# A change to a kernel

A Trainium2 kernel in Tile. Each change is traced through the code before it is run; then its result is given, and at the end why.

## The inputs

From the reference program:

~~~python
D_MODEL = 1024
BATCH = 1
SEQ = 2048
DEPTH = 1
HEAD_DIM = 64
A_HEADS = D_MODEL // 128
B_HEADS = D_MODEL // 256
C_HEADS = D_MODEL // 256
A_DIM = A_HEADS * HEAD_DIM
B_DIM = B_HEADS * HEAD_DIM
C_DIM = C_HEADS * HEAD_DIM
D_MIX = A_DIM + B_DIM + C_DIM
IN_SPLITS = (A_DIM, A_DIM, A_DIM, A_HEADS, 2 * B_DIM, B_DIM, B_HEADS, B_HEADS, B_DIM, C_DIM, C_DIM, C_DIM, C_DIM)
IN_WIDTH = 3 * A_DIM + A_HEADS + 4 * B_DIM + 2 * B_HEADS + 4 * C_DIM
Q_BLOCK = 128
MLSTM_CHUNK = 64
HGRN_CHUNK = 16
MLSTM_CONV = 4
FFN_CONV = 3
D_FF = ((8 * D_MODEL // 3 + 255) // 256) * 256
EPS = 1e-6
kernel_name = "hymba_fox_mlstm_hgrn2_trunk"
_drawn_inputs = setup_inputs
def setup_inputs(seed: int = 0) -> dict:
    key = jax.random.key(seed)
    ks = jax.random.split(key, 16)
    f32 = jnp.float32
    nrm = lambda k, shape, s: jax.random.normal(k, shape, f32) * s
    gate_offsets = jnp.concatenate([
        jnp.zeros((3 * A_DIM,), f32), jnp.linspace(1.0, 4.0, A_HEADS, dtype=f32),
        jnp.zeros((3 * B_DIM + B_HEADS,), f32), jnp.linspace(3.0, 6.0, B_HEADS, dtype=f32),
        jnp.zeros((B_DIM + 4 * C_DIM,), f32)])
    return {
        "x": nrm(ks[0], (BATCH, SEQ, D_MODEL), 1.0),
        "lb_logits": nrm(ks[1], (DEPTH, C_DIM), 0.5),
        "norm_mix_g": 1.0 + nrm(ks[2], (DEPTH, D_MODEL), 0.02),
        "w_in": nrm(ks[3], (DEPTH, D_MODEL, IN_WIDTH), D_MODEL ** -0.5),
        "b_in": nrm(ks[4], (DEPTH, IN_WIDTH), 0.02) + gate_offsets,
        "a_q_g": 1.0 + nrm(ks[5], (DEPTH, HEAD_DIM), 0.02),
        "a_k_g": 1.0 + nrm(ks[6], (DEPTH, HEAD_DIM), 0.02),
        "b_conv_w": nrm(ks[7], (DEPTH, MLSTM_CONV, 2 * B_DIM), MLSTM_CONV ** -0.5),
        "out_g": 1.0 + nrm(ks[8], (DEPTH, D_MIX), 0.02),
        "w_out": nrm(ks[9], (DEPTH, D_MIX, D_MODEL), D_MIX ** -0.5),
        "norm_ffn_g": 1.0 + nrm(ks[10], (DEPTH, D_MODEL), 0.02),
        "w_up": nrm(ks[11], (DEPTH, D_MODEL, 2 * D_FF), D_MODEL ** -0.5),
        "ffn_conv_w": nrm(ks[12], (DEPTH, FFN_CONV, 2 * D_FF), FFN_CONV ** -0.5),
        "ffn_conv_b": nrm(ks[13], (DEPTH, 2 * D_FF), 0.02),
        "w_down": nrm(ks[14], (DEPTH, D_FF, D_MODEL), D_FF ** -0.5),
    }
def setup_inputs(seed=0):
    import zlib
    import numpy as np
    out = dict(_drawn_inputs(seed))
    spreads = {}
    factors = {'a_q_g': 5.271, 'a_k_g': 5.204, 'out_g': 4.353, 'norm_ffn_g': 4.767, 'ffn_conv_b': 4.729}
    for name, (base, spread) in spreads.items():
        noise = np.random.default_rng([zlib.crc32(name.encode()), seed]).standard_normal(out[name].shape)
        drawn = base * np.exp(spread * noise) if base else spread * noise
        out[name] = __import__('jax').numpy.asarray(drawn.astype(out[name].dtype))
    for name, factor in factors.items():
        out[name] = (out[name] * factor).astype(out[name].dtype)
    return out
~~~

## The kernel

This version passes the check below. Parts that the changes do not touch are left out, as marked.

~~~python
from contextlib import ExitStack
import numpy as np
import concourse.bass as bass
import concourse.tile as tile
from concourse import mybir
from concourse._compat import with_exitstack
F32 = mybir.dt.float32
F32R = mybir.dt.float32r
BF16 = mybir.dt.bfloat16
U8 = mybir.dt.uint8
I32 = mybir.dt.int32
AF = mybir.ActivationFunctionType
ALU = mybir.AluOpType
AX = mybir.AxisListType
PSUM = bass.MemoryType.PSUM
DRAM = bass.MemoryType.DRAM
P = 128
T = 2048
D = 1024
DT = D // P
HD = 64
AH = 8
BH = 4
CH = 4
DFF = 2816
NP = DFF // P
BLK = 512
NBLK = T // BLK
HALF = 1024
EPS = 1e-6
NEG = -1e30
SB, PVB, PFB, SKEW, VB = 2, 1, 4, 2, 2
RZ, RA = 1.8, 2
LEAD0, LEAD = 6, 20
OFF_AQ, OFF_AK, OFF_AV, OFF_AF = 0, 512, 1024, 1536
OFF_BQK, OFF_BV, OFF_BI, OFF_BF, OFF_BO = 1544, 2056, 2312, 2316, 2320
OFF_CQ, OFF_CF, OFF_CI, OFF_CG = 2576, 2832, 3088, 3344
def shape_consts():
    i = np.arange(P)
    ident = np.eye(P, dtype=np.float32)
    mnat = np.where(i[None, :] > i[:, None], np.float32(NEG), np.float32(0)).astype(np.float32)
    mtr = np.where(i[None, :] < i[:, None], np.float32(NEG), np.float32(0)).astype(np.float32)
    s, t = i[:, None], i[None, :]
    masks = []
    h = 1
    while h < P:
        masks.append((s // (2 * h) == t // (2 * h)) & ((s // h) % 2 == 0) & ((t // h) % 2 == 1))
        h *= 2
    cmask = np.stack(masks, 0).astype(np.float32)
    selm = np.zeros((2 * BH, BH, P), np.float32)
    sel2 = np.zeros((BH, 2, P), np.float32)
    for h in range(BH):
        selm[BH + h, h, :] = 1.0
        sel2[h, h // 2, (h % 2) * HD : (h % 2 + 1) * HD] = 1.0
    return {
        "ident": ident,
        "mnat": mnat,
        "mtr": mtr,
        "cmask": cmask,
        "selm": selm,
        "sel2": sel2,
    }
class K:
    def __init__(self, ctx, tc, a, out):
        self.ctx, self.tc, self.nc, self.a, self.out = ctx, tc, tc.nc, a, out
        self.n = 0
    def nm(self, s):
        self.n += 1
        return f"{s}_{self.n}"
    def t(self, pool, shape, dt=F32, tag=None, bufs=None):
        kw = {} if bufs is None else {"bufs": bufs}
        return pool.tile(list(shape), dt, tag=tag, name=self.nm(tag), **kw)
def rms_scale(k, pool, out, ss, n, epsf, tag):
    nc = k.nc
    shp = list(ss.shape)
    ms = k.t(pool, shp, tag=tag + "m")
    h = k.t(pool, shp, tag=tag + "h")
    u = k.t(pool, shp, tag=tag + "u")
    nc.vector.tensor_scalar(out=ms, in0=ss, scalar1=1.0 / n, scalar2=EPS * epsf, op0=ALU.mult, op1=ALU.add)
    nc.vector.tensor_scalar(out=h, in0=ms, scalar1=-0.5, scalar2=None, op0=ALU.mult)
    nc.vector.tensor_scalar(
        out=out.bitcast(I32), in0=ms.bitcast(I32), scalar1=-0.5, scalar2=float(0x5F3759DF), op0=ALU.mult, op1=ALU.add
    )
    for _ in range(3):
        nc.vector.tensor_tensor(u, out, out, op=ALU.mult)
        nc.vector.tensor_tensor(u, u, h, op=ALU.mult)
        nc.vector.scalar_tensor_tensor(out, u, 1.5, out, op0=ALU.add, op1=ALU.mult)
def norm_to_T(k, pool, psum, ptag, x, gb, hi, lo, tok, xn=None):
    nc = k.nc
    ss = k.t(pool, [P, 1], tag="nss")
    if xn is None:
        xn = k.t(pool, [P, D], tag="xn")
        junk = xn
    else:
        junk = k.t(pool, [P, D], BF16, tag="z", bufs=3)
    nc.scalar.activation(junk, x, AF.Square, accum_out=ss)
    rstd = k.t(pool, [P, 1], tag="nrs")
    rms_scale(k, pool, rstd, ss, D, 1.0, "n")
    nc.vector.scalar_tensor_tensor(xn, x, rstd, gb, op0=ALU.mult, op1=ALU.mult)
    for q in range(2):
        ps = k.t(psum, [P, 4, P], tag=ptag, bufs=2)
        for j in range(4):
            dt = 4 * q + j
            nc.tensor.transpose(ps[:, j, :], xn[:, dt * P : (dt + 1) * P], k.ident)
        h = hi[:, 4 * q : 4 * q + 4, tok : tok + P]
        nc.scalar.activation(h, ps, AF.Copy)
        nc.vector.tensor_tensor(lo[:, 4 * q : 4 * q + 4, tok : tok + P], ps, h.bitcast(F32), op=ALU.subtract)
def load_split(k, wp, src, tag="w", n=2):
    nc = k.nc
    width = src.shape[1]
    hi = k.t(wp, [P, DT, width], F32R, tag=tag + "hi")
    lo = k.t(wp, [P, DT, width], F32R, tag=tag + "lo")
    for q in range(0, DT, n):
        raw = k.t(wp, [P, n, width], tag=tag + "raw")
        nc.sync.dma_start(raw, src[q * P : (q + n) * P, :].rearrange("(dt p) c -> p dt c", p=P))
        h = hi[:, q : q + n, :]
        nc.scalar.activation(h, raw, AF.Copy)
        nc.gpsimd.tensor_tensor(lo[:, q : q + n, :], raw, h.bitcast(F32), op=ALU.subtract)
    return hi, lo
def mm3(nc, out, lhs, rhs, n, lsl, rsl):
    for i in range(n):
        for j, (a, b) in enumerate(((0, 0), (0, 1), (1, 0))):
            nc.tensor.matmul(out, lsl(lhs[a], i), rsl(rhs[b], i), start=(i == 0 and j == 0), stop=(i == n - 1 and j == 2))
def z_norm(k, hf, pz, wp, psum, spare=()):
    hts = []
    for b in range(2):
        hi = k.t(pz, [P, DT, BLK], F32R, tag="hhi")
        lo = k.t(pz, [P, DT, BLK], F32R, tag="hlo")
        for tt in range(4):
            t0 = hf * HALF + b * BLK + tt * P
            xp, tag, bufs = ((wp, "wraw", 2), *spare)[(4 * b + tt) % (1 + len(spare))]
            x = k.t(xp, [P, D], tag=tag, bufs=bufs)
            k.nc.sync.dma_start(x, k.a["x"][0, t0 : t0 + P, :])
            norm_to_T(k, pz, psum, "t", x, k.gmix, hi, lo, tt * P, xn=x)
        hts.append((hi, lo))
    return hts
def z_groups(k, hf, hts, pz, wp, psum):
    nc = k.nc
    w_in, b_in = k.a["w_in"][0], k.a["b_in"][0]
    def nat_mm(ps, w, b, tt):
        mm3(nc, ps, hts[b], w, DT, lambda x, i: x[:, i, tt * P : (tt + 1) * P], lambda x, i: x[:, i, :])
    def ct_group(off, dst, r0, c):
        w = load_split(k, wp, w_in[:, off : off + 256], n=4)
        for b in range(2):
            for ct in range(2):
                ps = k.t(psum, [P, BLK], tag="w")
                mm3(nc, ps, w, hts[b], DT, lambda x, i: x[:, i, ct * P : (ct + 1) * P], lambda x, i: x[:, i, :])
                st = k.t(pz, [P, BLK], tag="z", bufs=3)
                nc.scalar.activation(st, ps, AF.Identity, bias=k.col[:, c + ct : c + ct + 1])
                t0 = hf * HALF + b * BLK
                nc.sync.dma_start(dst[r0 + ct * P : r0 + (ct + 1) * P, t0 : t0 + BLK], st)
                yield ct == 1
# ... lines 153 to 230 left out
    for i in order:
        for end in groups[i]:
            yield
            if end:
                break
def qk_norm_T(k, pz, psum, z, kind, g, t0):
    nc = k.nc
    hi = k.t(pz, [P, 2, 2 * P], F32R, tag="h", bufs=3)
# ... lines 239 to 245 left out
    nc.gpsimd.tensor_tensor(z8, z8, rstd.unsqueeze(2).broadcast_to([P, 8, HD]), op=ALU.mult)
    gcol = k.gq if kind == "q" else k.gk
    dhi, dlo = (k.s_qh, k.s_ql) if kind == "q" else (k.s_kh, k.s_kl)
    ps = k.t(psum, [P, 2, 2 * P], tag="t", bufs=2)
# ... lines 250 to 257 left out
    nc.scalar.activation(hi, ps, AF.Copy, scale=gcol)
    nc.vector.scalar_tensor_tensor(lo, ps, gcol, hi.bitcast(F32), op0=ALU.mult, op1=ALU.subtract)
    for dst, src in ((dhi, hi), (dlo, lo)):
# ... lines 261 to 263 left out
def log_sigmoid(k, lf, z):
    nc = k.nc
    n = z.shape[0]
    nc.vector.scalar_tensor_tensor(lf, z, -1.0, z, op0=ALU.mult, op1=ALU.max)
    nc.scalar.activation(lf, lf, AF.Tanh, scale=0.5)
    nc.scalar.activation(lf, lf, AF.Ln, scale=0.5, bias=k.half[0:n])
    nc.vector.scalar_tensor_tensor(lf, z, 0.0, lf, op0=ALU.min, op1=ALU.add)
def gates_a(k, pz, pr, blk):
    nc = k.nc
    A = slice(0, AH)
    def g(n, dt=F32):
        return k.t(pz, [P, BLK], dt, tag=f"g{n}", bufs=1)
    z, lf, cs, fc, fl = g(0), g(1), g(2), g(3, F32R), g(4, F32R)
# ... lines 277 to 285 left out
def gates_b(k, pz, pr, blk):
    nc = k.nc
    G, F = slice(0, 4), slice(32, 36)
    def g(n, dt=F32):
        return k.t(pz, [P, BLK], dt, tag=f"g{n}", bufs=1)
    def ch4(x):
        return x.rearrange("p (c l) -> p c l", l=P)
# ... lines 293 to 325 left out
def phase_b(k, blk, pb, psum):
    nc = k.nc
    t0 = blk * BLK
# ... lines 329 to 372 left out
        cs = slice(c * P, (c + 1) * P)
# ... lines 374 to 390 left out
        ps = [k.t(psum, [P, 2, P], tag="b") for _ in range(2)]
# ... lines 392 to 443 left out
    finish_heads(k, pb, num, r, gate, 1.0, t0, 512)
def finish_heads(k, pb, num, r, gate, epsf, t0, col):
    nc = k.nc
    sq = k.t(pb, [P, 16, HD], tag="p4", bufs=2)
    nc.scalar.activation(sq, num, AF.Square)
    ss = k.t(pb, [P, 16], tag="f_ss")
    nc.vector.tensor_reduce(ss, sq, axis=AX.X, op=ALU.add)
    if r is not None:
        nc.vector.tensor_tensor(ss, ss, r, op=ALU.mult)
        nc.vector.tensor_tensor(ss, ss, r, op=ALU.mult)
    s = k.t(pb, [P, 16], tag="f_s")
    rms_scale(k, pb, s, ss, HD, epsf, "f")
    if r is not None:
        nc.vector.tensor_tensor(s, s, r, op=ALU.mult)
    nc.vector.tensor_tensor(sq, num, s.unsqueeze(2).broadcast_to([P, 16, HD]), op=ALU.mult)
    nc.gpsimd.tensor_tensor(sq, sq, gate.rearrange("p c (h d) -> p (c h) d", d=HD), op=ALU.mult)
    nc.sync.dma_start(
        k.s_y[t0 // BLK][:, col : col + 256].rearrange("(tt p) c -> p tt c", p=P),
        sq.rearrange("p (c h) d -> p c (h d)", h=4),
    )
def phase_c(k, blk, pb, psum):
    nc = k.nc
    t0 = blk * BLK
    v = k.t(pb, [P, 4, 256], tag="v", bufs=VB)
    nc.sync.dma_start(v, k.s_n[t0 : t0 + BLK, 512:768].rearrange("(tt p) c -> p tt c", p=P))
    oc = k.t(pb, [P, 4, 2, 2, HD], tag="nd")
    for j in range(2):
        zq = k.t(pb, [P, BLK], tag="ld", bufs=2)
        nc.sync.dma_start(zq, k.s_c[j * P : (j + 1) * P, t0 : t0 + BLK])
        th = k.t(pb, [P, BLK], tag="ld", bufs=2)
        nc.sync.dma_start(th, k.s_c[256 + j * P : 256 + (j + 1) * P, t0 : t0 + BLK])
        nc.scalar.activation(th, th, AF.Tanh, scale=0.5)
        kk = k.t(pb, [P, BLK], tag="c", bufs=4)
        nc.vector.tensor_scalar(
            out=kk, in0=th, scalar1=k.lbn[:, j : j + 1], scalar2=k.lbb[:, j : j + 1], op0=ALU.mult, op1=ALU.add
        )
        tot = k.t(pb, [P, BLK], tag="c", bufs=4)
        nc.vector.tensor_scalar(
            out=tot, in0=th, scalar1=k.lbb[:, j : j + 1], scalar2=k.lba[:, j : j + 1], op0=ALU.mult, op1=ALU.add
        )
        q = k.t(pb, [P, BLK], tag="c", bufs=4)
        nc.scalar.activation(q, zq, AF.Tanh, scale=0.5)
        nc.vector.scalar_tensor_tensor(q, q, 1.0, zq, op0=ALU.add, op1=ALU.mult)
        att = [k.t(pb, [P, 4, P], tag="att", bufs=2) for i in range(2)]
        def level(lv):
            for i in range(2):
                r = slice(i * HD, (i + 1) * HD)
                ps = k.t(psum, [P, 4, P], tag="b")
                for c in range(4):
                    cs = slice(c * P, (c + 1) * P)
                    nc.tensor.matmul(ps[:, c, :], kk[r, cs], q[r, cs], start=True, stop=True)
                if lv < 0:
                    nc.vector.tensor_tensor(att[i], ps, k.cdiag.unsqueeze(1).broadcast_to([P, 4, P]), op=ALU.mult)
                else:
                    nc.vector.copy_predicated(att[i], k.cmask[:, lv, :].unsqueeze(1).broadcast_to([P, 4, P]), ps)
        level(-1)
        yield
        nc.vector.tensor_tensor(q, q, tot, op=ALU.mult)
        h, lv = 1, 0
        while h < P:
            level(lv)
            yield
            nb = BLK // (2 * h)
            t2 = tot.rearrange("p (n two) -> p n two", two=2)
            q3 = q.rearrange("p (n two h) -> p n two h", two=2, h=h)
            k3 = kk.rearrange("p (n two h) -> p n two h", two=2, h=h)
            nc.vector.tensor_tensor(
                q3[:, :, 1, :], q3[:, :, 1, :], t2[:, :, 0:1].broadcast_to([P, nb, h]), op=ALU.mult
            )
            nc.vector.tensor_tensor(
                k3[:, :, 0, :], k3[:, :, 0, :], t2[:, :, 1:2].broadcast_to([P, nb, h]), op=ALU.mult
            )
            nt = k.t(pb, [P, nb], tag=f"c_t{1 + lv % 2}")
            nc.vector.tensor_tensor(nt, t2[:, :, 0], t2[:, :, 1], op=ALU.mult)
            tot = nt
            h *= 2
            lv += 1
        for c in range(4):
            yield
            cs = slice(c * P, (c + 1) * P)
            po = [k.t(psum, [P, HD], tag="b") for _ in range(2)]
            for i in range(2):
                vh = v[:, c, (2 * j + i) * HD : (2 * j + i + 1) * HD]
                nc.tensor.matmul(po[i], att[i][:, c, :], vh, start=True, stop=False)
            for i in range(2):
                r = slice(i * HD, (i + 1) * HD)
                nc.tensor.matmul(po[i], q[r, cs], k.cstate[r, j, :], start=False, stop=True)
            for i in range(2):
                nc.scalar.activation(oc[:, c, j, i], po[i], AF.Copy)
            pk = k.t(psum, [P, P], tag="b")
            nc.tensor.transpose(pk, kk[:, cs], k.ident)
            kn = k.t(pb, [P, P], tag="c_kn")
            nc.scalar.activation(kn, pk, AF.Copy)
            pu = k.t(psum, [P, P], tag="b")
            nc.tensor.matmul(pu, kn, v[:, c, j * P : (j + 1) * P], start=True, stop=True)
            for i in range(2):
                r = slice(i * HD, (i + 1) * HD)
                nc.vector.scalar_tensor_tensor(
                    k.cstate[r, j, :],
# ... lines 543 to 548 left out
    gate = k.t(pb, [P, 4, 256], tag="p4", bufs=2)
    for c in range(0, 4, 2):
        gz = k.t(pb, [P, 2, 256], tag="ld", bufs=2)
        gc = gate[:, c : c + 2, :]
        nc.sync.dma_start(gz, k.s_n[t0 + c * P : t0 + (c + 2) * P, 768:1024].rearrange("(tt p) c -> p tt c", p=P))
        nc.scalar.activation(gc, gz, AF.Tanh, scale=0.5)
        nc.vector.scalar_tensor_tensor(gc, gc, 1.0, gz, op0=ALU.add, op1=ALU.mult)
    nc.gpsimd.tensor_tensor(gate, gate, k.gbc[:, 256:512].unsqueeze(1).broadcast_to([P, 4, 256]), op=ALU.mult)
    finish_heads(k, pb, oc.rearrange("p c j i d -> p (c j i) d"), None, gate, 4.0, t0, 768)
def att_prep(k, h, pa, psum, st):
    nc = k.nc
    r = slice(h * HD, (h + 1) * HD)
    QA, KA, QB, KB = (k.t(pa, [P, T], F32R, tag=t) for t in ("QA", "KA", "QB", "KB"))
    V = k.t(pa, [P, 16, 130], F32R, tag="V")
    st.update(QA=QA, KA=KA, QB=QB, KB=KB, V=V, h=h, o=None)
    def ld(dst, src):
        nc.sync.dma_start(dst.bitcast(F32), src)
    ld(QB[0:64], k.s_qh[r])
    ld(KB[0:64], k.s_kh[r])
    ld(QB[64:66], k.s_one[0:2])
    ld(KB[64:66], k.s_fc[h])
    ld(KB[66:67], k.s_one[2:3])
    ld(QA[0:64], k.s_qh[r])
    ld(QA[64:128], k.s_ql[r])
    ld(KA[0:64], k.s_kl[r])
    ld(KA[64:128], k.s_kh[r])
    ld(V, k.s_v[:, h, :].rearrange("(jt p) c -> p jt c", p=P))
    for qb in range(4):
        mx = k.t(pa, [P, 4, 4], tag="mx")
        if qb < 3:
            nc.vector.memset(mx, NEG)
        for i in range(4):
            q0 = qb * BLK + i * P
            for kb in range(qb + 1):
                last = kb == qb
                n = P * (i + 1) if last else BLK
                nn = max(n, 256)
                ps = k.t(psum, [P, BLK], tag="m", bufs=2)
                nc.tensor.matmul(
                    ps[:, 0:nn], QB[0:66, q0 : q0 + P], KB[0:66, kb * BLK : kb * BLK + nn], start=True, stop=not last
                )
                if last:
                    nc.tensor.matmul(ps[:, n - P : n], k.identb, k.mnat, start=False, stop=True)
                nc.vector.tensor_reduce(mx[:, i, kb : kb + 1], ps[:, 0:n], axis=AX.X, op=ALU.max)
                if i < 3 or not last:
                    yield
        m4 = k.t(pa, [P, 4], tag="m4")
        nc.vector.tensor_reduce(m4, mx, axis=AX.X, op=ALU.max)
        pm = k.t(psum, [4, P], tag="m", bufs=2)
        nc.tensor.transpose(pm, m4, k.ident)
        mr = k.t(pa, [4, P], F32R, tag="mr")
        nc.vector.tensor_copy(mr, pm)
        nc.sync.dma_start(
            QB[66:67, qb * BLK : (qb + 1) * BLK].bitcast(F32).rearrange("o (i q) -> o i q", q=P), mr.bitcast(F32)
        )
        yield
def att_scores(k, st, pa, psum, qb, j):
    nc = k.nc
    QA, KA, QB, KB = (st[x] for x in ("QA", "KA", "QB", "KB"))
    js = slice(j * P, (j + 1) * P)
    d = max(j - 4 * qb, 0)
    c0 = min(d * P, 256)
    q0 = d * P
    qs = slice(qb * BLK + c0, (qb + 1) * BLK)
    ps = k.t(psum, [P, BLK], tag="s", bufs=SB)
    nc.tensor.matmul(ps[:, c0:], KB[0:67, js], QB[0:67, qs], start=True, stop=False)
    nc.tensor.matmul(ps[:, c0:], KA[:, js], QA[:, qs], start=False, stop=j < 4 * qb)
    if j >= 4 * qb:
        nc.tensor.matmul(ps[:, q0 : q0 + P], k.identb, k.mtr, start=False, stop=d < 3)
        if d == 3:
            nc.tensor.matmul(ps[:, c0:q0], k.identb, k.allneg, start=False, stop=True)
    pf = k.t(pa, [P, BLK], tag="pf", bufs=PFB)
    nc.scalar.activation(pf[:, c0:], ps[:, c0:], AF.Exp)
    ph = k.t(pa, [P, BLK], F32R, tag="ph", bufs=PFB)
    if j % 2:
        nc.vector.tensor_copy(ph[:, c0:], pf[:, c0:])
    else:
        nc.scalar.activation(ph[:, c0:], pf[:, c0:], AF.Copy)
    pl = k.t(pa, [P, BLK], F32R, tag="pl", bufs=PFB)
    eng = nc.vector if j % 3 == 2 else nc.gpsimd
    eng.tensor_tensor(pl[:, c0:], pf[:, c0:], ph[:, c0:].bitcast(F32), op=ALU.subtract)
    return c0, ph, pl
def att_values(k, st, pa, psum, qb, j, c0, ph, pl):
    nc = k.nc
    V = st["V"]
    if j == 0:
        st["po"] = k.t(psum, [65, BLK], tag="pv", bufs=PVB)
        if qb == 0:
            st["o"] = k.t(pa, [P, 16, 65], tag="ao")
    po, o = st["po"], st["o"]
    nj = 4 * qb + 4
    nc.tensor.matmul(po[:, c0:], V[:, j, 0:65], ph[:, c0:], start=j == 0, stop=False)
    nc.tensor.matmul(po[0:64, c0:], V[:, j, 65:129], ph[:, c0:], start=False, stop=False)
    nc.tensor.matmul(po[:, c0:], V[:, j, 0:65], pl[:, c0:], start=False, stop=j == nj - 1)
    if j < nj - 1:
        return
    oT = k.t(pa, [65, BLK], tag="oT", bufs=1)
    nc.scalar.activation(oT, po, AF.Copy)
    pt = k.t(psum, [P, 4, 65], tag="m", bufs=2)
    for tt in range(4):
        nc.tensor.transpose(pt[:, tt, :], oT[:, tt * P : (tt + 1) * P], k.ident[0:65, 0:65])
    nc.vector.tensor_copy(o[:, 4 * qb : 4 * qb + 4, :], pt)
    if st["h"] == AH - 1:
        att_finish(k, st["h"], pa, o, 4 * qb, 4)
    elif qb == 3:
        att_finish(k, st["h"], pa, o, 0, 16)
def att_finish(k, h, pa, o, t0, n):
    nc = k.nc
    o = o[:, t0 : t0 + n, :]
    r = slice(h * HD, (h + 1) * HD)
    num = o[:, :, 0:64]
    rl = k.t(pa, [P, n], tag="rl")
    nc.vector.reciprocal(rl, o[:, :, 64])
    sq = k.t(pa, [P, n, HD], tag="asq", bufs=1)
    nc.scalar.activation(sq, num, AF.Square)
    ss = k.t(pa, [P, n], tag="ass")
    nc.vector.tensor_reduce(ss, sq, axis=AX.X, op=ALU.add)
    nc.vector.tensor_tensor(ss, ss, rl, op=ALU.mult)
    nc.vector.tensor_tensor(ss, ss, rl, op=ALU.mult)
    s = k.t(pa, [P, n], tag="as")
    rms_scale(k, pa, s, ss, HD, 1.0, "a")
    nc.vector.tensor_tensor(s, s, rl, op=ALU.mult)
    nc.vector.tensor_tensor(sq, num, s.unsqueeze(2).broadcast_to([P, n, HD]), op=ALU.mult)
    nc.gpsimd.tensor_tensor(sq, sq, k.ga[:, r].unsqueeze(1).broadcast_to([P, n, HD]), op=ALU.mult)
    for i in range(0, n, 4):
        nc.sync.dma_start(
            k.s_y[(t0 + i) // 4][:, h * HD : (h + 1) * HD].rearrange("(tt p) d -> p tt d", p=P), sq[:, i : i + 4, :]
        )
def attention(k, pa, psum):
    sts = [{} for _ in range(AH)]
    def preps():
        for h in range(AH):
            yield from att_prep(k, h, pa, psum, sts[h])
    prep = preps()
    for _ in range(LEAD0):
        next(prep)
        yield
    lead, pend = LEAD0, []
    for st in sts:
        for qb in range(4):
            for j in range(4 * qb + 4):
                pend.append((st, pa, psum, qb, j, *att_scores(k, st, pa, psum, qb, j)))
                if len(pend) > SKEW:
                    att_values(k, *pend.pop(0))
                for _ in range(2 if lead < LEAD else 1):
                    next(prep, None)
                    lead += 1
                lead -= 1
                yield
    for x in pend:
        att_values(k, *x)
    yield
def w_out_load(k, pw):
    nc = k.nc
    whi = k.t(pw, [P, DT, D], F32R, tag="wohi")
    wlo = k.t(pw, [P, DT, D], F32R, tag="wolo")
    for ct in range(DT):
        raw = k.t(pw, [P, D], tag="woraw")
        nc.sync.dma_start(raw, k.a["w_out"][0, ct * P : (ct + 1) * P, :])
        nc.scalar.activation(whi[:, ct, :], raw, AF.Copy)
        nc.gpsimd.tensor_tensor(wlo[:, ct, :], raw, whi[:, ct, :].bitcast(F32), op=ALU.subtract)
    return whi, wlo
def phase_out(k, w, po, psum):
    nc, a = k.nc, k.a
    order = list(range(8, 16)) + list(range(8))
    def load(i):
        y = k.t(po, [P, D], tag="yin")
        nc.sync.dma_start(y, k.s_y[i // 4][i % 4 * P : (i % 4 + 1) * P, :])
        nc.sync.dma_start(k.x2[:, i % 8, :], a["x"][0, i * P : (i + 1) * P, :])
        yh = k.t(po, [P, DT, P], F32R, tag="yh")
        yl = k.t(po, [P, DT, P], F32R, tag="yl")
        for q in range(2):
            ps = k.t(psum, [P, 4, P], tag="ty")
            for j in range(4):
                ct = 4 * q + j
                nc.tensor.transpose(ps[:, j, :], y[:, ct * P : (ct + 1) * P], k.ident)
            qs = slice(4 * q, 4 * q + 4)
            nc.scalar.activation(yh[:, qs, :], ps, AF.Copy)
            nc.vector.tensor_tensor(yl[:, qs, :], ps, yh[:, qs, :].bitcast(F32), op=ALU.subtract)
        return yh, yl
    def norm(i):
        j = i % 8
        norm_to_T(k, po, psum, "tn", k.x2[:, j, :], k.gffn, k.h2hi, k.h2lo, j * P)
        if i >= 8:
            ts = slice(j * P, (j + 1) * P)
            nc.sync.dma_start(k.s_x2[ts, :], k.x2[:, j, :])
            nc.sync.dma_start(k.s_hh[:, :, ts], k.h2hi[:, :, ts].bitcast(F32))
            nc.sync.dma_start(k.s_hl[:, :, ts], k.h2lo[:, :, ts].bitcast(F32))
    y = load(order[0])
    for n, i in enumerate(order):
        ynext = load(order[n + 1]) if n + 1 < len(order) else None
        x2 = k.x2[:, i % 8, :]
        for m in range(2):
            ps = k.t(psum, [P, BLK], tag="w", bufs=4)
            ns = slice(m * BLK, (m + 1) * BLK)
            mm3(nc, ps, y, w, DT, lambda v, c: v[:, c, :], lambda v, c: v[:, c, ns])
            nc.vector.tensor_tensor(x2[:, ns], ps, x2[:, ns], op=ALU.add)
        if n > 0:
            norm(order[n - 1])
        y = ynext
    norm(order[-1])
def ffn_half(k, hf, wp, gp, psum):
    nc, a = k.nc, k.a
    w_up, w_down = a["w_up"][0], a["w_down"][0]
    GRP = 2
    def up_tile(ct):
        w = load_split(k, wp, w_up[:, ct * P : (ct + 1) * P], tag="u", n=4)
        ps = k.t(psum, [P, HALF], tag="u")
        for n in range(2):
            ns = slice(n * BLK, (n + 1) * BLK)
            for dt in range(DT):
                for j, (x, y) in enumerate(((w[0], k.h2hi), (w[0], k.h2lo), (w[1], k.h2hi))):
                    nc.tensor.matmul(
                        ps[:, ns], x[:, dt, :], y[:, dt, ns], start=(dt == 0 and j == 0), stop=(dt == DT - 1 and j == 2)
                    )
        def cw(j):
            return k.fcol[:, j, ct : ct + 1]
        u = k.t(gp, [P, HALF], tag="u")
        nc.scalar.activation(u, ps, AF.Identity, scale=cw(2), bias=cw(3))
        nc.vector.scalar_tensor_tensor(u[:, 1:], ps[:, :-1], cw(1), u[:, 1:], op0=ALU.mult, op1=ALU.add)
        nc.vector.scalar_tensor_tensor(u[:, 2:], ps[:, :-2], cw(0), u[:, 2:], op0=ALU.mult, op1=ALU.add)
        if hf == 0:
            nc.scalar.activation(k.halo[:, ct, :], ps[:, HALF - 2 :], AF.Copy)
        else:
            ha = k.halo[:, ct, :]
            nc.vector.scalar_tensor_tensor(u[:, 0:2], ha, cw(0), u[:, 0:2], op0=ALU.mult, op1=ALU.add)
            nc.vector.scalar_tensor_tensor(u[:, 0:1], ha[:, 1:2], cw(1), u[:, 0:1], op0=ALU.mult, op1=ALU.add)
        return u
    def pair(p):
        ug = up_tile(p)
        nc.scalar.activation(ug, ug, AF.Silu)
        uu = up_tile(NP + p)
        nc.vector.tensor_tensor(uu, ug, uu, op=ALU.mult)
        gh = k.t(gp, [P, HALF], F32R, tag="gh")
        gl = k.t(gp, [P, HALF], F32R, tag="gl")
        nc.scalar.activation(gh, uu, AF.Copy)
        nc.gpsimd.tensor_tensor(gl, uu, gh.bitcast(F32), op=ALU.subtract)
        raw = k.t(wp, [P, D], tag="draw", bufs=1)
        nc.sync.dma_start(raw, w_down[p * P : (p + 1) * P, :])
        dh = k.t(wp, [P, D], F32R, tag="dh")
        dl = k.t(wp, [P, D], F32R, tag="dl")
        nc.scalar.activation(dh, raw, AF.Copy)
        nc.vector.tensor_tensor(dl, raw, dh.bitcast(F32), op=ALU.subtract)
        return gh, gl, dh, dl
    def down(group, last):
        for i in range(8):
            ts = slice(i * P, (i + 1) * P)
            ps = k.t(psum, [P, D], tag="d")
            for m, (gh, gl, dh, dl) in enumerate(group):
                for j, (x, y) in enumerate(((gh, dh), (gh, dl), (gl, dh))):
                    for n in range(2):
                        ns = slice(n * BLK, (n + 1) * BLK)
                        nc.tensor.matmul(
                            ps[:, ns], x[:, ts], y[:, ns], start=(m == 0 and j == 0), stop=(m == len(group) - 1 and j == 2)
                        )
            nc.vector.tensor_tensor(k.x2[:, i, :], k.x2[:, i, :], ps, op=ALU.add)
            if last:
                t0 = hf * HALF + i * P
                nc.sync.dma_start(k.out[0, t0 : t0 + P, :], k.x2[:, i, :])
    pend, group = None, []
    for p in range(NP):
        group.append(pair(p))
        if pend is not None:
            down(pend, False)
            pend = None
        if len(group) == GRP:
            pend, group = group, []
    down(pend, True)
def tile_trunk(tc, a, out, stop=None):
    with ExitStack() as ctx:
        _trunk(ctx, tc, a, out, stop)
def merge(main, side, rate):
    due = 0.0
    for _ in main:
        due += rate
        while due >= 1.0:
            due -= 1.0
            if next(side, side) is side:
                break
def _trunk(ctx, tc, a, out, stop):
    nc = tc.nc
    k = K(ctx, tc, a, out)
    def pool(stack, name, bufs, **kw):
        if kw.get("space") is not DRAM:
            kw["reuse_waits"] = "tile"
        return stack.enter_context(tc.tile_pool(name=name, bufs=bufs, **kw))
    dp = pool(ctx, "scratch", 1, space=DRAM)
    for name, shape in (
        ("s_qh", [512, T]),
        ("s_ql", [512, T]),
        ("s_kh", [512, T]),
        ("s_kl", [512, T]),
        ("s_v", [T, AH, 130]),
        ("s_fc", [AH, 2, T]),
        ("s_bqk", [512, T]),
        ("s_c", [512, T]),
        ("s_n", [T, 1024]),
        ("s_rows", [NBLK, P, BLK]),
        ("s_x2", [HALF, 1024]),
        ("s_hh", [P, DT, HALF]),
        ("s_hl", [P, DT, HALF]),
        ("s_one", [3, T]),
    ):
        setattr(k, name, dp.tile(shape, F32, tag=name, name=name))
    k.s_y = [dp.tile([BLK, 1024], F32, tag=f"s_y{b}", name=f"s_y{b}") for b in range(NBLK)]
    cp = pool(ctx, "const", 1)
    k.ident = cp.tile([P, P], F32, tag="ident", name="ident")
    nc.sync.dma_start(k.ident, a["ident"])
    k.halo = cp.tile([P, 2 * NP, 2], F32, tag="halo", name="halo")
    k.fcol = cp.tile([P, 4, 2 * NP], F32, tag="fcol", name="fcol")
    with ExitStack() as mix:
        cm = pool(mix, "cmix", 1)
        def mconst(name, shape, dt=F32, src=None):
            t = cm.tile(list(shape), dt, tag=name, name=name)
            if src is not None:
                nc.gpsimd.dma_start(t, src)
            return t
        bc = ExitStack()
        pb = pool(bc, "bc", 1, side="right")
        psb = pool(bc, "psb", 3, space=PSUM, side="right")
        with ExitStack() as zs:
            pz = pool(zs, "z", 2)
            wp = pool(zs, "w", 2)
            psw = pool(zs, "psw", 3, space=PSUM)
            k.gmix = pz.tile([P, D], F32, tag="gmix", name="gmix", bufs=1)
            nc.sync.dma_start(k.gmix, a["norm_mix_g"][0:1, :].broadcast_to([P, D]))
            hts = z_norm(k, 0, pz, wp, psw, ((pb, "v", VB), (pb, "p4", 2)))
            consts(k, a, cp, mconst, pz, psw, cm)
            for _ in z_groups(k, 0, hts, pz, wp, psw):
                pass
            hts = z_norm(k, 1, pz, wp, psw)
            merge(z_groups(k, 1, hts, pz, wp, psw), mixers(k, (0, 1), pb, psb), RZ)
        with ExitStack() as at:
            pa = pool(at, "att", 2)
            psa = pool(at, "psa", SB, space=PSUM)
            k.ga = pa.tile([P, 512], F32, tag="ga", name="ga", bufs=1)
            nc.sync.dma_start(k.ga, a["out_g"][0:1, 0:512].broadcast_to([P, 512]))
            att = attention(k, pa, psa)
            for n, _ in enumerate(mixers(k, (2, 3), pb, psb)):
                for _ in range(RA):
                    next(att, None)
            bc.close()
            wo = ExitStack()
            w = w_out_load(k, pool(wo, "wo", 1, side="right"))
            for _ in att:
                pass
    fx = pool(ctx, "ffnx", 1)
    k.gffn = fx.tile([P, D], F32, tag="gffn", name="gffn")
    nc.sync.dma_start(k.gffn, a["norm_ffn_g"][0:1, :].broadcast_to([P, D]))
    k.x2 = fx.tile([P, 8, D], F32, tag="x2", name="x2")
    k.h2hi = fx.tile([P, DT, HALF], F32R, tag="h2hi", name="h2hi")
    k.h2lo = fx.tile([P, DT, HALF], F32R, tag="h2lo", name="h2lo")
    with ExitStack() as os_:
        po = pool(os_, "po", 2)
        pso = pool(os_, "pso", 2, space=PSUM)
        phase_out(k, w, po, pso)
    wo.close()
    with ExitStack() as fs:
        wp = pool(fs, "fw", 3)
        gp = pool(fs, "fg", 3)
        psf = pool(fs, "psf", 2, space=PSUM)
        for hf in range(2):
            if hf == 1:
                for dt in range(DT):
                    nc.sync.dma_start(k.h2hi[:, dt, :].bitcast(F32), k.s_hh[:, dt, :])
                    nc.sync.dma_start(k.h2lo[:, dt, :].bitcast(F32), k.s_hl[:, dt, :])
                for i in range(8):
                    nc.sync.dma_start(k.x2[:, i, :], k.s_x2[i * P : (i + 1) * P, :])
            ffn_half(k, hf, wp, gp, psf)
def mixers(k, blks, pb, psum):
    for b in blks:
        yield from phase_b(k, b, pb, psum)
        yield from phase_c(k, b, pb, psum)
def consts(k, a, cp, mconst, pz, psum, cm):
    nc = k.nc
    def cast(dst, src):
        raw = cm.tile([P, P], F32, tag="craw", name=k.nm("craw"))
        nc.gpsimd.dma_start(raw, src)
        nc.vector.tensor_copy(dst, raw)
    k.identb = mconst("identb", [P, P], BF16)
    k.mnat = mconst("mnat", [P, P], BF16)
    k.mtr = mconst("mtr", [P, P], BF16)
    k.allneg = mconst("allneg", [P, P], BF16)
    k.cmask = mconst("cmask", [P, 7, P], U8)
    nc.vector.tensor_copy(k.identb, k.ident)
    cast(k.mnat, a["mnat"])
    cast(k.mtr, a["mtr"])
    nc.vector.memset(k.allneg, NEG)
    for i in range(7):
        cast(k.cmask[:, i, :], a["cmask"][i])
    k.cdiag = k.ident
    k.selm = mconst("selm", [2 * BH, BH, P], F32, a["selm"])
    k.sel2 = mconst("sel2", [BH, 2, P], F32, a["sel2"])
    k.gbc = mconst("gbc", [P, 512], F32, a["out_g"][0:1, 512:1024].broadcast_to([P, 512]))
    nc.vector.tensor_scalar(out=k.gbc, in0=k.gbc, scalar1=0.5, scalar2=None, op0=ALU.mult)
    k.half = mconst("half", [P, 1])
    nc.vector.memset(k.half, 0.5)
    sc = mconst("scan", [36, BLK])
    k.scan1 = k.scanc = sc
    for r, v in ((2, -1.0), (1, 1.0), (0, 1.0)):
        nc.vector.memset(sc, v)
        for b in range(NBLK):
            nc.gpsimd.dma_start(k.s_one[r : r + 1, b * BLK : (b + 1) * BLK], sc[0:1])
    nc.vector.memset(sc.rearrange("p (c l) -> p c l", l=P)[32:36, :, 0:1], 0.0)
    k.carry = mconst("carry", [AH, 3])
    nc.vector.memset(k.carry, 0.0)
    nc.vector.memset(k.carry[:, 2:3], NEG)
    k.bstate = mconst("bstate", [P, 2, 65])
    nc.vector.memset(k.bstate, 0.0)
    k.cstate = mconst("cstate", [P, 2, HD])
    nc.vector.memset(k.cstate, 0.0)
    b_in = a["b_in"][0]
    pk = k.t(pz, [28, P], tag="pk", bufs=1)
    def row(r, src):
        nc.gpsimd.dma_start(pk[r : r + src.shape[0] // P, :], src.rearrange("(c p) -> c p", p=P))
    row(0, b_in[OFF_BQK : OFF_BQK + 512])
    row(4, b_in[OFF_CQ : OFF_CQ + 512])
# ... lines 966 to 968 left out
    for r, g in ((26, a["a_q_g"]), (27, a["a_k_g"])):
        for i in range(2):
            nc.gpsimd.dma_start(pk[r : r + 1, i * HD : (i + 1) * HD], g)
    k.col = mconst("col", [P, 28])
    ps = k.t(psum, [P, 28], tag="t", bufs=2)
    nc.tensor.transpose(ps, pk, k.ident[0:28, 0:28])
# ... lines 975 to 978 left out
    for i, src in enumerate((a["ffn_conv_w"][0, 0], a["ffn_conv_w"][0, 1], a["ffn_conv_w"][0, 2], a["ffn_conv_b"][0])):
        fr = k.t(pz, [2 * NP, P], tag="fr", bufs=1)
        nc.gpsimd.dma_start(fr, src.rearrange("(c p) -> c p", p=P))
        ps = k.t(psum, [P, 2 * NP], tag="t", bufs=2)
# ... lines 983 to 996 left out
_INS = [
# ... lines 998 to 1000 left out
def kernel(**inputs):
# ... lines 1002 to 1004 left out
    src = {n: np.ascontiguousarray(inputs[n]) for n in _INS}
    src.update(shape_consts())
    arrays, a = {}, {}
    for n, v in src.items():
        arrays[f"in_{n}_dram"] = v
        a[n] = nc.dram_tensor(f"in_{n}_dram", v.shape, mybir.dt.from_np(v.dtype), kind="ExternalInput").ap()
    out = nc.dram_tensor("out_0_dram", (1, T, D), F32, kind="ExternalOutput").ap()
# ... lines 1012 to 1016 left out
~~~

## The check

Each version is built for the chip and then run in the instruction-level simulator with its race detector on. The run must end, and the outputs must be finite and agree with the reference within bounds. A version can fail by a data race, a semaphore race, a deadlock, NaN or inf, wrong values, a read of memory that it has not written, or a refusal by the build. The simulator fills memory that was never written with NaN and refuses most reads of bytes that still belong to an earlier tile. Tile gives a tile its slot at its first write; tiles of one tag take their slots in the order in which the code first writes them, while other ready work may be reordered; a deadlock over slots is found when the kernel is built.

## Change 1, to the kernel above

~~~diff
--- before.py
+++ after.py
@@ -30,8 +30,9 @@
 EPS = 1e-6
 NEG = -1e30
 SB, PVB, PFB, SKEW, VB = 2, 1, 4, 2, 2
-RZ, RA = 1.8, 2
+RZ, RA = 0.6, 2
 LEAD0, LEAD = 6, 20
+PHM, PLM = 3, 5
 OFF_AQ, OFF_AK, OFF_AV, OFF_AF = 0, 512, 1024, 1536
 OFF_BQK, OFF_BV, OFF_BI, OFF_BF, OFF_BO = 1544, 2056, 2312, 2316, 2320
 OFF_CQ, OFF_CF, OFF_CI, OFF_CG = 2576, 2832, 3088, 3344
@@ -44,9 +45,10 @@
     masks = []
     h = 1
     while h < P:
-        masks.append((s // (2 * h) == t // (2 * h)) & ((s // h) % 2 == 0) & ((t // h) % 2 == 1))
+        m = (s // (2 * h) == t // (2 * h)) & ((s // h) % 2 == 0)
+        masks.append(m[:, (i // h) % 2 == 1])
         h *= 2
-    cmask = np.stack(masks, 0).astype(np.float32)
+    cmask = np.concatenate(masks, 1).astype(np.float32)
     selm = np.zeros((2 * BH, BH, P), np.float32)
     sel2 = np.zeros((BH, 2, P), np.float32)
     for h in range(BH):
@@ -485,18 +487,32 @@
         nc.scalar.activation(q, zq, AF.Tanh, scale=0.5)
         nc.vector.scalar_tensor_tensor(q, q, 1.0, zq, op0=ALU.add, op1=ALU.mult)
         att = [k.t(pb, [P, 4, P], tag="att", bufs=2) for i in range(2)]
-        def level(lv):
+        def diagonal():
             for i in range(2):
                 r = slice(i * HD, (i + 1) * HD)
                 ps = k.t(psum, [P, 4, P], tag="b")
                 for c in range(4):
                     cs = slice(c * P, (c + 1) * P)
                     nc.tensor.matmul(ps[:, c, :], kk[r, cs], q[r, cs], start=True, stop=True)
-                if lv < 0:
-                    nc.vector.tensor_tensor(att[i], ps, k.cdiag.unsqueeze(1).broadcast_to([P, 4, P]), op=ALU.mult)
-                else:
-                    nc.vector.copy_predicated(att[i], k.cmask[:, lv, :].unsqueeze(1).broadcast_to([P, 4, P]), ps)
-        level(-1)
+                nc.vector.tensor_tensor(att[i], ps, k.ident.unsqueeze(1).broadcast_to([P, 4, P]), op=ALU.mult)
+        def level(lv):
+            h = 1 << lv
+            def second(x):
+                return x.rearrange("p (n two h) -> p n two h", two=2, h=h)[:, :, 1, :]
+            for i in range(2):
+                r = slice(i * HD, (i + 1) * HD)
+                ps = k.t(psum, [P, 4, HD], tag="b")
+                for c in range(4):
+                    cs = slice(c * P, (c + 1) * P)
+                    nc.tensor.matmul(
+                        ps[:, c, :].rearrange("p (n h) -> p n h", h=h), kk[r, cs], second(q[r, cs]), start=True, stop=True
+                    )
+                nc.vector.copy_predicated(
+                    att[i].rearrange("p c (n two h) -> p c n two h", two=2, h=h)[:, :, :, 1, :],
+                    k.cmask[:, lv, :].rearrange("p (n h) -> p n h", h=h).unsqueeze(1).broadcast_to([P, 4, HD // h, h]),
+                    ps.rearrange("p c (n h) -> p c n h", h=h),
+                )
+        diagonal()
         yield
         nc.vector.tensor_tensor(q, q, tot, op=ALU.mult)
         h, lv = 1, 0
@@ -555,11 +571,14 @@
         nc.vector.scalar_tensor_tensor(gc, gc, 1.0, gz, op0=ALU.add, op1=ALU.mult)
     nc.gpsimd.tensor_tensor(gate, gate, k.gbc[:, 256:512].unsqueeze(1).broadcast_to([P, 4, 256]), op=ALU.mult)
     finish_heads(k, pb, oc.rearrange("p c j i d -> p (c j i) d"), None, gate, 4.0, t0, 768)
+def qb_order(h):
+    return (2, 3, 0, 1) if h == AH - 1 else (0, 1, 2, 3)
 def att_prep(k, h, pa, psum, st):
     nc = k.nc
     r = slice(h * HD, (h + 1) * HD)
-    QA, KA, QB, KB = (k.t(pa, [P, T], F32R, tag=t) for t in ("QA", "KA", "QB", "KB"))
-    V = k.t(pa, [P, 16, 130], F32R, tag="V")
+    ph = k.pah[h % 2]
+    QA, KA, QB, KB = (k.t(ph, [P, T], F32R, tag=t) for t in ("QA", "KA", "QB", "KB"))
+    V = k.t(ph, [P, 16, 130], F32R, tag="V")
     st.update(QA=QA, KA=KA, QB=QB, KB=KB, V=V, h=h, o=None)
     def ld(dst, src):
         nc.sync.dma_start(dst.bitcast(F32), src)
@@ -573,7 +592,7 @@
     ld(KA[0:64], k.s_kl[r])
     ld(KA[64:128], k.s_kh[r])
     ld(V, k.s_v[:, h, :].rearrange("(jt p) c -> p jt c", p=P))
-    for qb in range(4):
+    for qb in qb_order(h):
         mx = k.t(pa, [P, 4, 4], tag="mx")
         if qb < 3:
             nc.vector.memset(mx, NEG)
@@ -620,12 +639,12 @@
     pf = k.t(pa, [P, BLK], tag="pf", bufs=PFB)
     nc.scalar.activation(pf[:, c0:], ps[:, c0:], AF.Exp)
     ph = k.t(pa, [P, BLK], F32R, tag="ph", bufs=PFB)
-    if j % 2:
+    if j % PHM == PHM - 1:
         nc.vector.tensor_copy(ph[:, c0:], pf[:, c0:])
     else:
         nc.scalar.activation(ph[:, c0:], pf[:, c0:], AF.Copy)
     pl = k.t(pa, [P, BLK], F32R, tag="pl", bufs=PFB)
-    eng = nc.vector if j % 3 == 2 else nc.gpsimd
+    eng = nc.vector if j % PLM == PLM - 1 else nc.gpsimd
     eng.tensor_tensor(pl[:, c0:], pf[:, c0:], ph[:, c0:].bitcast(F32), op=ALU.subtract)
     return c0, ph, pl
 def att_values(k, st, pa, psum, qb, j, c0, ph, pl):
@@ -633,7 +652,7 @@
     V = st["V"]
     if j == 0:
         st["po"] = k.t(psum, [65, BLK], tag="pv", bufs=PVB)
-        if qb == 0:
+        if st["o"] is None:
             st["o"] = k.t(pa, [P, 16, 65], tag="ao")
     po, o = st["po"], st["o"]
     nj = 4 * qb + 4
@@ -684,8 +703,8 @@
         next(prep)
         yield
     lead, pend = LEAD0, []
-    for st in sts:
-        for qb in range(4):
+    for h, st in enumerate(sts):
+        for qb in qb_order(h):
             for j in range(4 * qb + 4):
                 pend.append((st, pa, psum, qb, j, *att_scores(k, st, pa, psum, qb, j)))
                 if len(pend) > SKEW:
@@ -708,17 +727,17 @@
         nc.scalar.activation(whi[:, ct, :], raw, AF.Copy)
         nc.gpsimd.tensor_tensor(wlo[:, ct, :], raw, whi[:, ct, :].bitcast(F32), op=ALU.subtract)
     return whi, wlo
-def phase_out(k, w, po, psum):
+def phase_out(k, w, py, psy, po, psum):
     nc, a = k.nc, k.a
     order = list(range(8, 16)) + list(range(8))
     def load(i):
-        y = k.t(po, [P, D], tag="yin")
+        y = k.t(py, [P, D], tag="yin")
         nc.sync.dma_start(y, k.s_y[i // 4][i % 4 * P : (i % 4 + 1) * P, :])
-        nc.sync.dma_start(k.x2[:, i % 8, :], a["x"][0, i * P : (i + 1) * P, :])
-        yh = k.t(po, [P, DT, P], F32R, tag="yh")
-        yl = k.t(po, [P, DT, P], F32R, tag="yl")
+        nc.sync.dma_start(k.x2[i % 8], a["x"][0, i * P : (i + 1) * P, :])
+        yh = k.t(py, [P, DT, P], F32R, tag="yh")
+        yl = k.t(py, [P, DT, P], F32R, tag="yl")
         for q in range(2):
-            ps = k.t(psum, [P, 4, P], tag="ty")
+            ps = k.t((psy, psum)[q], [P, 4, P], tag="ty", bufs=1)
             for j in range(4):
                 ct = 4 * q + j
                 nc.tensor.transpose(ps[:, j, :], y[:, ct * P : (ct + 1) * P], k.ident)
@@ -728,18 +747,18 @@
         return yh, yl
     def norm(i):
         j = i % 8
-        norm_to_T(k, po, psum, "tn", k.x2[:, j, :], k.gffn, k.h2hi, k.h2lo, j * P)
+        norm_to_T(k, po, psum, "tn", k.x2[j], k.gffn, k.h2hi, k.h2lo, j * P)
         if i >= 8:
             ts = slice(j * P, (j + 1) * P)
-            nc.sync.dma_start(k.s_x2[ts, :], k.x2[:, j, :])
+            nc.sync.dma_start(k.s_x2[ts, :], k.x2[j])
             nc.sync.dma_start(k.s_hh[:, :, ts], k.h2hi[:, :, ts].bitcast(F32))
             nc.sync.dma_start(k.s_hl[:, :, ts], k.h2lo[:, :, ts].bitcast(F32))
     y = load(order[0])
     for n, i in enumerate(order):
         ynext = load(order[n + 1]) if n + 1 < len(order) else None
-        x2 = k.x2[:, i % 8, :]
+        x2 = k.x2[i % 8]
         for m in range(2):
-            ps = k.t(psum, [P, BLK], tag="w", bufs=4)
+            ps = k.t((psy, psum)[n % 2], [P, BLK], tag="w", bufs=2)
             ns = slice(m * BLK, (m + 1) * BLK)
             mm3(nc, ps, y, w, DT, lambda v, c: v[:, c, :], lambda v, c: v[:, c, ns])
             nc.vector.tensor_tensor(x2[:, ns], ps, x2[:, ns], op=ALU.add)
@@ -801,10 +820,10 @@
                         nc.tensor.matmul(
                             ps[:, ns], x[:, ts], y[:, ns], start=(m == 0 and j == 0), stop=(m == len(group) - 1 and j == 2)
                         )
-            nc.vector.tensor_tensor(k.x2[:, i, :], k.x2[:, i, :], ps, op=ALU.add)
+            nc.vector.tensor_tensor(k.x2[i], k.x2[i], ps, op=ALU.add)
             if last:
                 t0 = hf * HALF + i * P
-                nc.sync.dma_start(k.out[0, t0 : t0 + P, :], k.x2[:, i, :])
+                nc.sync.dma_start(k.out[0, t0 : t0 + P, :], k.x2[i])
     pend, group = None, []
     for p in range(NP):
         group.append(pair(p))
@@ -880,6 +899,7 @@
             merge(z_groups(k, 1, hts, pz, wp, psw), mixers(k, (0, 1), pb, psb), RZ)
         with ExitStack() as at:
             pa = pool(at, "att", 2)
+            k.pah = [pool(at, f"att{i}", 1) for i in (1, 0)][::-1]
             psa = pool(at, "psa", SB, space=PSUM)
             k.ga = pa.tile([P, 512], F32, tag="ga", name="ga", bufs=1)
             nc.sync.dma_start(k.ga, a["out_g"][0:1, 0:512].broadcast_to([P, 512]))
@@ -892,16 +912,18 @@
             w = w_out_load(k, pool(wo, "wo", 1, side="right"))
             for _ in att:
                 pass
+    py = pool(wo, "y", 2, side="right")
+    psy = pool(wo, "psy", 1, space=PSUM, side="right")
     fx = pool(ctx, "ffnx", 1)
     k.gffn = fx.tile([P, D], F32, tag="gffn", name="gffn")
     nc.sync.dma_start(k.gffn, a["norm_ffn_g"][0:1, :].broadcast_to([P, D]))
-    k.x2 = fx.tile([P, 8, D], F32, tag="x2", name="x2")
+    k.x2 = [fx.tile([P, D], F32, tag=f"x2_{i}", name=f"x2_{i}") for i in range(8)]
     k.h2hi = fx.tile([P, DT, HALF], F32R, tag="h2hi", name="h2hi")
     k.h2lo = fx.tile([P, DT, HALF], F32R, tag="h2lo", name="h2lo")
     with ExitStack() as os_:
         po = pool(os_, "po", 2)
         pso = pool(os_, "pso", 2, space=PSUM)
-        phase_out(k, w, po, pso)
+        phase_out(k, w, py, psy, po, pso)
     wo.close()
     with ExitStack() as fs:
         wp = pool(fs, "fw", 3)
@@ -913,7 +935,7 @@
                     nc.sync.dma_start(k.h2hi[:, dt, :].bitcast(F32), k.s_hh[:, dt, :])
                     nc.sync.dma_start(k.h2lo[:, dt, :].bitcast(F32), k.s_hl[:, dt, :])
                 for i in range(8):
-                    nc.sync.dma_start(k.x2[:, i, :], k.s_x2[i * P : (i + 1) * P, :])
+                    nc.sync.dma_start(k.x2[i], k.s_x2[i * P : (i + 1) * P, :])
             ffn_half(k, hf, wp, gp, psf)
 def mixers(k, blks, pb, psum):
     for b in blks:
@@ -922,21 +944,20 @@
 def consts(k, a, cp, mconst, pz, psum, cm):
     nc = k.nc
     def cast(dst, src):
-        raw = cm.tile([P, P], F32, tag="craw", name=k.nm("craw"))
+        raw = cm.tile([P, P], F32, tag="craw", name=k.nm("craw"))[:, 0 : src.shape[1]]
         nc.gpsimd.dma_start(raw, src)
         nc.vector.tensor_copy(dst, raw)
     k.identb = mconst("identb", [P, P], BF16)
     k.mnat = mconst("mnat", [P, P], BF16)
     k.mtr = mconst("mtr", [P, P], BF16)
     k.allneg = mconst("allneg", [P, P], BF16)
-    k.cmask = mconst("cmask", [P, 7, P], U8)
+    k.cmask = mconst("cmask", [P, 7, HD], U8)
     nc.vector.tensor_copy(k.identb, k.ident)
     cast(k.mnat, a["mnat"])
     cast(k.mtr, a["mtr"])
     nc.vector.memset(k.allneg, NEG)
     for i in range(7):
-        cast(k.cmask[:, i, :], a["cmask"][i])
-    k.cdiag = k.ident
+        cast(k.cmask[:, i, :], a["cmask"][:, i * HD : (i + 1) * HD])
     k.selm = mconst("selm", [2 * BH, BH, P], F32, a["selm"])
     k.sel2 = mconst("sel2", [BH, 2, P], F32, a["sel2"])
     k.gbc = mconst("gbc", [P, 512], F32, a["out_g"][0:1, 512:1024].broadcast_to([P, 512]))
~~~

### Trace

1. Hunks in order.
   - Constants: `RZ` 1.8→0.6, new `PHM, PLM`.
   - `shape_consts`: `cmask` becomes [128, 448].
   - `phase_c`: `diagonal()` plus a half-width `level`, PSUM tag "b" [P,4,64].
   - `qb_order`: head 7 runs 2,3,0,1. `att_prep` takes QA..V from `k.pah[h % 2]`.
   - `att_scores`: engine choice for `ph` and `pl`. `att_values`: "ao" when `st["o"] is None`.
   - `phase_out`: `py`/`psy` pools, `ty` bufs=1, `w` bufs=2, `k.x2` a list of 8. The FFN and the reload follow it.
   - `_trunk`: pools att1, att0, y, psy. `consts`: `cmask` [P,7,64], `cdiag` dropped.

2. Mask layout. For each h, `m[:, (i // h) % 2 == 1]` keeps 64 columns in rising t. At h=1 these are t=1,3,..,127; at h=64 they are 64..127. Concatenated on axis 1 they give 7·64 = 448, and `a["cmask"][:, i * HD : (i + 1) * HD]` picks block i. `cast` slices `raw` to 64 or 128 columns by `src.shape[1]`, and DMA fills exactly those before the copy. Layout agrees.

3. `level`. At lv=0, `second(q[r, cs])` is [64, 64, 1] with step 2; at lv=3, [64, 8, 8]; at lv=6, [64, 1, 64]. The output view `(n h)` has the same shape, and 4·64·4 = 1024 bytes lie within one bank. Each matmul has `start=True, stop=True` and its own columns, so a cleared has_written bit harms nothing. The predicated copy has destination, mask and data all [P, 4, 64/h, h]; one tensor is in PSUM and the write goes to SBUF. Are the dropped columns needed? The old mask was zero there, and `diagonal()` has already written all 128 columns of `att[i]`. This closes at the `k.ident.unsqueeze(1)` multiply.

4. `cdiag`. Printed uses are replaced by `k.ident`. Lines 329 to 443 of `phase_b` are partly hidden, and no use of that name can be read there.

5. Head 7 order. Does `QB[66:67]` of block 2 exist when qb=2 is scored? Prep makes 4(qb+1) yields per block: 12, 16, 4, 8, with `mr`'s DMA before the last one of each. The lead climbs from 6 to 20 in 14 steps and holds. Head 7 step 0 has 20 prep yields issued, 12 needed. Step 12 (qb=3) has 32, 28 needed. At step 28 all 40 are done. "ao" is made at qb=2, and `att_finish(..., 4 * qb, 4)` reads only the four tiles just copied. The row is in time.

6. Attention pools. `(1, 0)` reversed gives `pah[0]` = att0 and `pah[1]` = att1. One slot in each replaces two in one pool, 4·8192 + 8320 = 41088 bytes per head as before. Prep of head h+2 begins 20 steps before head h+1 ends, at its step 20, when head h's pending values have been issued. There is no cycle over slots. The engine changes keep SBUF operands only; GpSimd sees `pf`, `ph`, `pl`, never PSUM.

7. `phase_out`. PSUM: psy holds ty 1 + w 2 = 3 banks; pso holds ty 1 + w 2 + tn 2 = 5; the total is 8, as before. The `ty` tile is read by ScalarE and VectorE and then released, before the next transposes need it. `yin`, `yh`, `yl` keep two slots, enough for trips n and n+1. SBUF bytes move from `po` to `py` without growth. `x2[0]` is reloaded at n=7, after `norm(8)` at n=1 has read it. Right-side pools close psy, y, wo, in LIFO order. Nothing fails here.

8. `RZ`. `merge` adds 0.6 per yield of `z_groups` and calls `next(side, side)` when `due` reaches 1. Trips: 0.6 none, 1.2 one, 0.8 none, 1.4 one. After `for _ in main` ends, is the rest of `mixers(k, (0, 1), ...)` drained? No line in `merge` does it, and the generator is a temporary argument. The next one built is `mixers(k, (2, 3), ...)`. So completion needs 0.6·M ≥ S + 1, for M main yields and S side yields.

9. S from printed lines. `phase_c` yields, per j, 1 after `diagonal`, 7 in the `while`, 4 in the chunk loop: 12. Two j give 24 per block, and two blocks 48. `phase_b`'s yields are in hidden lines and only add. At least 49 calls are needed, hence M ≥ 82, more with `phase_b`.

10. M. `ct_group` yields 2·2 = 4 per 256 columns; bqk 512, cq 256 and cf 256 make 16. The natural-layout groups are hidden. `nat_mm` takes one 128-token tile of 8 per half. `load_split`'s default n=2 matches the 4 KiB `wraw` tile at width 512. The remaining columns, 1536 + 1024, make about five groups of 8, or 40; gates and one split group bring M to about 60 to 75. Then 0.6·M is 36 to 45, below 49. At 1.8 it was 108 to 135, room for `phase_b` too. The exact M rests on hidden lines; ten groups of 256 would give about 100, or 60 calls, still tight once `phase_b` is counted.

11. What a short side leaves. The last piece of `phase_c` for block 1 holds `finish_heads(..., t0, 768)`, the only writer of `s_y[1][:, 768:1024]`. If it stops inside `phase_b` of that block or before it, `phase_b`'s columns 512:768 go too. `load(i)` for i = 4..7 reads `k.s_y[1]` across all 1024 columns. Those DRAM bytes have no writer, so the read meets unwritten memory. `cstate` would also miss updates for blocks 2 and 3, but that gives finite error, overshadowed by the unwritten read.

12. Weighing. The masks, head order, pools and `x2` split hold as printed. The one fault found is the undrained `merge` at rate 0.6, independent of schedule and dependent only on the yield counts. The forecast is that mixers for blocks 0 and 1 are cut off and `phase_out` reads never-written parts of `s_y[1]`. The doubt lies in the hidden yields of `z_groups`.

Verdict before the run: it reads memory that it has not written, or goes out of bounds (chance of passing: 29 in 100).

### Result

The version produced NaN or inf.

~~~text
NonfiniteError: s_y0_71 has 32768 nan elements, 25%
~~~

## Trying a fix

Steps 8 and 11 found it, but placed the stop too late. In `s_y0_71`, 32768 NaN at 25% is 128 rows by 256 of 1024 columns: `load(0)` meets unwritten 768:1024. Block 0 stopped inside `phase_c`. One shared generator lets attention resume what `merge` leaves.

~~~diff
--- before.py
+++ after.py
@@ -897,5 +897,6 @@
                 pass
             hts = z_norm(k, 1, pz, wp, psw)
-            merge(z_groups(k, 1, hts, pz, wp, psw), mixers(k, (0, 1), pb, psb), RZ)
+            side = mixers(k, range(NBLK), pb, psb)
+            merge(z_groups(k, 1, hts, pz, wp, psw), side, RZ)
         with ExitStack() as at:
             pa = pool(at, "att", 2)
@@ -905,5 +906,5 @@
             nc.sync.dma_start(k.ga, a["out_g"][0:1, 0:512].broadcast_to([P, 512]))
             att = attention(k, pa, psa)
-            for n, _ in enumerate(mixers(k, (2, 3), pb, psb)):
+            for n, _ in enumerate(side):
                 for _ in range(RA):
                     next(att, None)
~~~

The attention loop runs `side` to its end before `bc.close()`, so all four blocks reach both `finish_heads` calls and the states pass on in block order. `merge` stopped inside block 0, far from block 2, whose inputs come from the second half. The mixers use only `pb`, `psb` and constants, which outlive the z pools. The remaining risk is a second fault in the narrow masks, head 7 order or `phase_out` pools; those traced clean, so a pass is likely. Chance of passing: 87 in 100.

The patched version passed the check.

The run confirms that resuming the one generator removes the NaN; it was not run on a chip. It cures the fault, keeps `RZ` at 0.6 and adds no barrier. The mixer calls left by the projection phase now fall beside attention. By the code, draining `side` inside `merge` would also do; that was not run. The forecast's "use only `pb`, `psb` and constants" is false: `phase_c` also reads `k.s_n` and `k.s_c`; for `phase_b` it guessed at left-out lines. No run tested another hunk alone.

## Why change 1 failed

A Python generator issues only the code that `next` reaches. `merge` ends with `main` and returns without draining `side`, and a temporary generator's remaining code is never issued. Before the change, the rate of 1.8 gave three times as many calls, which was enough. The rule is plain generator semantics in the code; the NaN fill comes from the checker. A chip would be harmed too: the instructions do not exist, so stale DRAM is read and `cstate` misses updates.

The trace in hindsight. The forecast was right about the cause; the check reported the unwritten read as NaN, and in `s_y[0]`, not in the `s_y[1]` that step 12 named. Step 8 decided it, and it holds. Step 11 described the mildest cut, in `s_y[1]`; the run shows an earlier one, and `load(0)` precedes `load(4)`. So 0.6·M fell short of `phase_b`'s yields for one block plus 25, where step 9 needed at least 49 calls for both blocks. Step 10's 60 to 75 rested on left-out lines and guesses, and the message gives no exact M. The doubt whether the side might still finish is settled. The `cdiag` doubt of step 4 is settled by the patched version, which also drops that name and passes.

To carry over. When two generators are interleaved at a rate, find the line that drains the side one before its outputs are read. Where there is none, count the calls it needs against those it gets, again after each change to the rate or to the yields of either.
